# A change to a kernel

A Trainium2 kernel in Tile. Each change is traced through the code before it is run; then its result is given, and at the end why.

## The inputs

From the reference program:

~~~python
D_MODEL = 1024
BATCH = 1
SEQ = 512
DEPTH = 1
D_BRANCH = 512
N_BRANCHES = 3
EPS = 1e-6
GMLP_CHUNK = 128
GMLP_GROUPS = 4
GMLP_GDIM = D_BRANCH // GMLP_GROUPS
GLA_HEADS = 4
GLA_DK = D_BRANCH // 2 // GLA_HEADS
GLA_DV = D_BRANCH // GLA_HEADS
GLA_GATE_RANK = 16
GLA_GATE_TAU = 16.0
GLA_CHUNK = 64
DSA_HEADS = 4
DSA_HDIM = D_BRANCH // DSA_HEADS
DSA_IDX_HEADS = 4
DSA_IDX_DIM = 64
DSA_QBLOCK = 128
DSA_TOPK_MAX = 256
N_BUCKETS = 32
MAX_DISTANCE = 128
N_GROUPS = 4
EXPERTS_PER_GROUP = 4
N_EXPERTS = N_GROUPS * EXPERTS_PER_GROUP
D_EXPERT = 256
TOPK_IN_GROUP = 2
IN_SIZES = (
    D_BRANCH, D_BRANCH,
    GLA_HEADS * GLA_DK, GLA_HEADS * GLA_DK,
    GLA_HEADS * GLA_DV, GLA_HEADS * GLA_DV,
    GLA_GATE_RANK,
    DSA_HEADS * DSA_HDIM, DSA_HEADS * DSA_HDIM, DSA_HEADS * DSA_HDIM,
    DSA_IDX_HEADS * DSA_IDX_DIM, DSA_IDX_DIM, DSA_IDX_HEADS,
    N_BRANCHES * D_MODEL,
)
N_IN = sum(IN_SIZES)
kernel_name = "hybrid_gmlp_gla_dsa_hier_moe"
~~~

The reference program's inputs, by name, type and shape:

~~~text
x: float32 [1, 512, 1024]
c: float32 [1, 1024]
w_mod: float32 [1, 1024, 6144]
b_mod: float32 [1, 6144]
g_norm1: float32 [1, 1024]
g_norm2: float32 [1, 1024]
w_in: float32 [1, 1024, 7508]
gmlp_ln_g: float32 [1, 512]
gmlp_ln_b: float32 [1, 512]
gmlp_w_s: float32 [1, 4, 128, 128]
gmlp_b_s: float32 [1, 4, 128]
gla_w_gate2: float32 [1, 16, 256]
gla_b_gate: float32 [1, 256]
gla_norm_g: float32 [1, 128]
dsa_qnorm_g: float32 [1, 128]
dsa_knorm_g: float32 [1, 128]
rel_bias: float32 [32, 4]
w_branch: float32 [1, 3, 512, 1024]
b_branch_gate: float32 [1, 3, 1024]
w_out: float32 [1, 1024, 1024]
w_group: float32 [1, 1024, 4]
b_group: float32 [1, 4]
w_router: float32 [1, 1024, 16]
b_router: float32 [1, 16]
w_exp_gate: float32 [1, 16, 1024, 256]
w_exp_up: float32 [1, 16, 1024, 256]
w_exp_down: float32 [1, 16, 256, 1024]
~~~

## The kernel

This version passes the check below. Parts that the changes do not touch are left out, as marked.

~~~python
import math
from contextlib import ExitStack
from types import SimpleNamespace
import numpy as np
import concourse.bass as bass
import concourse.tile as tile
from concourse import mybir
from concourse.bass import ds
from concourse._compat import with_exitstack
FT = mybir.dt.float32
FR = mybir.dt.float32r
I32 = mybir.dt.int32
AF = mybir.ActivationFunctionType
OP = mybir.AluOpType
AX = mybir.AxisListType
# ... lines 16 to 26 left out
COLS = {"au": 0, "av": 512, "gq": 1024, "gk": 1280, "gv": 1536, "gr": 2048, "lr": 2560, "dq": 2576,
        "dk": 3088, "dv": 3600, "iq": 4112, "ik": 4368, "iw": 4432, "ga": 4436}
TOK = [n + str(i) for n in ("gv", "gr", "av", "dq", "dk", "dv") for i in range(2)]
C_IOTA, C_TOK, C_KC, C_KT, C_KE, C_KO, C_LST = 0, 128, 132, 180, 228, 276, 324
C_END = 452
PRE = 4
# ... lines 33 to 48 left out
def constants():
# ... lines 50 to 82 left out
    oh = (np.arange(32)[:, None] == bucket[::-1][None, :]).astype(np.float32)
    return np.eye(128, dtype=np.float32), c, neg, oh, tl
def lay_out(a):
# ... lines 86 to 93 left out
    for n in TILES_T:
        if n == "sp":
            blocks[n] = sp
        else:
            c0 = COLS[n[:2]] + 128 * int(n[2:])
# ... lines 99 to 101 left out
    for n in TOK:
        c0 = COLS[n[:2]] + 256 * int(n[2:])
# ... lines 104 to 106 left out
    bm = f["b_mod"][0]
# ... lines 108 to 130 left out
PV_G1, PV_SH, PV_SC, PV_BG, PV_Q, PV_K, PV_C, PV_G2 = 0, 8, 16, 24, 48, 49, 50, 58
def bcast(ap, n, off=0, p=128):
    return bass.AP(tensor=ap.tensor, offset=ap.offset + off, ap=[[0, p], [1, n]])
# ... lines 134 to 142 left out
        for _, n, g in due:
# ... lines 144 to 151 left out
def trunk(ctx: ExitStack, tc: tile.TileContext, I, out, dbg=None):
# ... lines 153 to 157 left out
    V, A, G, T, SY = nc.vector, nc.scalar, nc.gpsimd, nc.tensor, nc.sync
    consts = ctx.enter_context(tc.tile_pool(name="consts", bufs=1))
    dram = ctx.enter_context(tc.tile_pool(name="dram", bufs=1, space=DRAM))
    pmm = ctx.enter_context(tc.tile_pool(name="pmm", bufs=3, space=PSUM))
    pms = ctx.enter_context(tc.tile_pool(name="pms", bufs=5, space=PSUM))
    sm = ctx.enter_context(tc.tile_pool(name="sm", bufs=2))
    ph1 = ExitStack()
    def pool(name, st=ph1, bufs=1, side="left"):
        return st.enter_context(tc.tile_pool(name=name, bufs=bufs, side=side, reuse_waits="tile"))
# ... lines 167 to 169 left out
    wps = ExitStack()
# ... lines 171 to 176 left out
    BUFS = {"Y": 2, "YB": 2, "MG": 2, "T1": 1, "T2": 1, "T3": 1, "E": 2}
    def bank(name="ms"):
        return (pmm if name == "mm" else pms).tile([128, 512], FT, name="bank_" + name)
    def sml(name="s"):
        return sp_.tile([128, 512], FT, name=name, tag="s")
    def big(tag, name, dt=FT, n=2048):
        return {"Y": mp, "YB": mp, "T1": bp, "T2": bp}.get(tag, bt_).tile([128, n], dt, name=name, tag=tag, bufs=BUFS[tag])
    def pair(tag, name):
        return [big(tag, name + x, FR).rearrange("p (k t) -> p k t", k=4) for x in "hl"]
    def mm3(o, l, r, first, last, order=((0, 0), (0, 1), (1, 0))):
# ... lines 187 to 192 left out
    def split(hi, lo, src, eng=None, scale=None):
        if scale is None:
            A.activation(hi, src, AF.Copy)
            (eng or V).tensor_tensor(lo, src, hi.bitcast(FT), OP.subtract)
        else:
            A.activation(hi, src, AF.Copy, scale=scale)
            V.scalar_tensor_tensor(lo, src, scale, hi.bitcast(FT), OP.mult, OP.subtract)
    ident = consts.tile([128, 128], FT, name="ident")
    pv = consts.tile([128, 66], FT, name="pv")
# ... lines 202 to 204 left out
    ones_c = consts.tile([128, 128], FR, name="ones_c")
# ... lines 206 to 223 left out
    def split_unit(raw, k, hl=None, eng=None):
# ... lines 225 to 235 left out
        {"V": V, "G": G}[eng].tensor_tensor(fu[i][1], first_raw[i], fu[i][0].bitcast(FT), OP.subtract)
# ... lines 237 to 261 left out
    def x_t(ti, dcs=range(7)):
# ... lines 263 to 302 left out
        {"V": V, "G": G}[eng].tensor_tensor(hT[1][:, dc], hf_.pop(dc), hT[0][:, dc].bitcast(FT), OP.subtract)
# ... lines 304 to 315 left out
        for _ in range(n):
# ... lines 317 to 348 left out
    mod_d = dram.tile([2, 1024], FT, name="mod_d")
    wv = Weave()
    R = SimpleNamespace()
# ... lines 352 to 354 left out
        for _ in range(min(n, len(bg))):
# ... lines 356 to 404 left out
    def job_m(name, evac, hl=None):
# ... lines 406 to 429 left out
    def indexer():
# ... lines 431 to 454 left out
        for ti in range(NT):
# ... lines 456 to 459 left out
        lst = []
        for ti in (1, 2, 3):
# ... lines 462 to 487 left out
        for r, _, f in sorted(lst, key=lambda a: (a[0], a[1])):
# ... lines 489 to 498 left out
        SY.dma_start(m_d, bass.AP(tensor=u_d.tensor, offset=u_d.offset, ap=[[0, 128], [640, 4], [1, 640]]))
    gqk_t = big("T1", "gqkT").rearrange("p (a h t) -> p a h t", a=2, h=2)
    st = {}
# ... lines 502 to 524 left out
    def gla():
        ghl, gv, sg, yb = st["ghl"], st["gv"], st["sg"], st["yb"]
        P = c1.tile([128, 2, 256], FT, name="P")
# ... lines 528 to 675 left out
    def gmlp_ln():
# ... lines 677 to 689 left out
        rv = sm.tile([128, 4], FT, name="lrs", bufs=1)
        for ti in range(NT):
# ... lines 692 to 696 left out
        for ti in range(NT):
# ... lines 698 to 814 left out
    def qk_norm(qr, nm, i, j):
        dst = st["qT" if nm == "dq" else "kT"]
        sq = sml("sq")
        qr4 = qr.rearrange("p (a c) -> p a c", a=4)
        G.tensor_tensor(sq, qr, qr, OP.mult)
# ... lines 820 to 822 left out
        V.tensor_reduce(s4, sq.rearrange("p (a c) -> p a c", a=4), AX.X, OP.add)
        rsqrt(r4, s4, 1.0 / 128, 4)
        V.tensor_tensor(qr4, qr4, r4[:, :, None].to_broadcast([128, 4, 128]), OP.mult)
# ... lines 826 to 831 left out
        if nm == "dq":
            A.activation(o, pi, AF.Copy, scale=gqk)
        else:
            A.activation(o, pi, AF.Copy)
    def mod_unit(hf, kt, q):
        def fn(raw):
            if (kt, q) == (0, 0):
                st["acc", hf] = big("E", "acc")
            st["accn", hf] = st.get(("accn", hf), 0) + 1
            acc = st["acc", hf]
            c = slice(1024 * q, 1024 * q + 1024)
# ... lines 843 to 847 left out
    def mod_rows(hf):
        while st.get(("accn", hf), 0) < 16:
            yield 1
        acc = st["acc", hf]
        o = st["mod", hf] = big("T3" if hf else "E", "modb")
        hl = []
        def halves(j):
# ... lines 855 to 857 left out
            h = [sp_.tile([128, 512], FR, name="acc" + x, tag="s") for x in "hl"]
            A.activation(h[0], c, AF.Copy)
            G.tensor_tensor(h[1], c, h[0].bitcast(FT), OP.subtract)
            hl.append(h)
# ... lines 862 to 864 left out
        for j in range(4):
            s = slice(j * 512, (j + 1) * 512)
            halves(j + 2)
            gain = hf == 1 and j < 2
            bm = acc[:, s] if gain else o[:, s]
            A.dma_start(bm, bcast(I["b_mod"], 512, off=2048 * (hf + 1) + j * 512))
            if gain:
                A.dma_start(o[:, s], bcast(I["g_norm2"], 512, off=512 * j))
            b = bank()
            for i in range(2):
                T.matmul(b, ones_c, hl[j][i], start=i == 0, stop=i == 1)
            yield 1
            V.tensor_tensor(bm, b, bm, OP.add)
# ... lines 878 to 889 stand in the diff
        V.tensor_copy(R.tok, tk[:, :, None].to_broadcast([128, 4, 4]))
        for i in (0, 3):
            G.tensor_copy(R.tw[:, :, :, i], tk[:, None, :].to_broadcast([128, 16, 4]))
# ... lines 893 to 899 stand in the diff
        t2 = sml("shr")
        V.tensor_reduce(t2[:, 0:27], t.rearrange("p k n -> p n k"), AX.X, OP.add)
        yield 2
        b = bank()
        T.matmul(b[:, 0:27], ones_c.bitcast(FT), t2[:, 0:27], start=True, stop=True)
        yield 1
        V.tensor_tensor(R.brb, R.brb, b[:, 0:27], OP.add)
    mods = [(hf, kt, q) for hf in (1, 0) for kt in range(8) for q in range(2)]
    def some_mods(n):
        for _ in range(min(n, len(mods))):
            m = mods.pop(0)
            job_a(*m, mod_unit(*m))
    for nm in ("dq", "dk"):
        for i in range(2):
            def ev(b, j, i=i, nm=nm):
                qr = sml("qr")
                A.activation(qr, b.rearrange("p t c -> p (t c)"), AF.Copy)
                wv.start(qk_norm(qr, nm, i, j), 1)
            job_m(f"{nm}{i}", ev)
            if (nm, i) == ("dk", 0):
                def f():
                    while not st.get("gla_done"):
# ... lines 922 to 926 left out
    for i in range(2):
        def ev(b, j, i=i):
            A.activation(st["dv"][:, 2 * j:2 * j + 2, i * 256:(i + 1) * 256], b, AF.Copy)
        job_m(f"dv{i}", ev)
        some_mods(MODS[2])
    def attend(h, ti):
        wd = 128 * (ti + 1)
        qT, kT, dv = st["qT"], st["kT"], st["dv"]
        if ti == 0:
            bt = sml("bt")
            SY.dma_start(bt, bass.AP(tensor=m_d.tensor, offset=m_d.offset + h * 640 + 127, ap=[[4 * 640 - 1, 128], [1, 512]]))
# ... lines 938 to 943 left out
        L = sml("L")
        V.scalar_tensor_tensor(L[:, 0:wd], b[:, 0:wd], 128 ** -0.5, bt[:, 384 - 128 * ti:512], OP.mult, OP.add)
        mx, nm, z, rz = [sm.tile([128, 1], FT, name=n, bufs=3) for n in ("mx", "nmx", "z", "rz")]
# ... lines 947 to 949 left out
        A.activation(L[:, 0:wd], L[:, 0:wd], AF.Exp, bias=nm, accum_out=z)
# ... lines 951 to 956 left out
        pT = sml("pT")
        A.activation(pT[:, 0:wd], pt[:, 0:wd], AF.Copy)
# ... lines 959 to 990 left out
    RAWS = ["E"] + ["X"] * 5 + ["MG", "MG", "T1", "T2"]
    NRAW = 2 * len(RAWS) + 2
    raws, ids, duo = {}, {}, {}
    wset = lambda e: e if e <= EX else e - 1
    EX, GL = 6, 13
# ... lines 996 to 1000 left out
    for e in range(16):
        nxt = [(e + 1, 0), (e + 1, 1)] if e < 15 else []
        SEQ += ([(e, 2), (e, 3)] + nxt if e == PRE - 1 else nxt + [(e, 2), (e, 3)]) + [(e, 4), (e, 5)]
    AT = {x: j for j, x in enumerate(SEQ)}
    held = []
    def load_raw(j, hold=False, eng=SY):
        if j >= 96:
            return
        if hold:
            held.append(j)
            return
        e, i = SEQ[j]
        if e >= PRE:
            if e not in ids:
                v = R.ex_i if e == EX else R.perm[:, e - PRE:e - PRE + 1]
                ids[e] = nc.sync.value_load(v[0:1], min_val=0, max_val=15)
            e = ids[e]
        if j >= NRAW:
            raws[j] = raws[j - NRAW]
            if j % 2 == 0:
                duo[j] = duo[j - NRAW]
        elif j % 2:
            raws[j] = raws[j - 1, 1]
        else:
            k = RAWS[j // 2] if j < 2 * len(RAWS) else "P"
            t = {"X": lambda: R.rawx.tile([128, 2048], FT, name="raw_x"),
                 "P": lambda: R.ep.tile([128, 2048], FT, name="raw_p", bufs=1)}.get(k, lambda: big(k, "raw_e"))()
            raws[j], raws[j, 1] = t[:, 0:1024], t[:, 1024:2048]
            duo[j] = t
        hf = i // 2 if i < 4 else i - 4
        if eng is SY and HOLD_FROM <= j < HOLD_TO:
            SY.value_load(raws[j - AHEAD][0:1, 0:1].bitcast(I32))
        eng.dma_start(raws[j], expert_src(e, i % 2 if i < 4 else 2)[:, hf * 1024:hf * 1024 + 1024])
    def load_x():
        st["x1"] = [big(t, "x1").rearrange("p (t c) -> p t c", t=2) for t in ("T1", "T2")]
        for j in range(2):
            SY.dma_start(st["x1"][j], I["x"][256 * j:256 * j + 256].rearrange("(t p) d -> p t d", p=128))
    def f():
        while not st.get("att_done"):
            wv.tick()
        st["mgs"] = [[big(t, "mgs", FR).rearrange("p (k t) -> p k t", k=4) for t in r] for r in (("Y", "Y"), ("YB", "YB"))]
# ... lines 1042 to 1045 left out
    branch(2)
    def f():
        for i in range(2):
            dump(f"mg{i}", st["mg"][i])
        hps.close()
        rp = pool("rp", ctx, side="right")
# ... lines 1052 to 1058 stand in the diff
        G.memset(R.EL, OFF)
        G.memset(R.MT, OFF)
        A.dma_start(R.wrs, I["wr"].rearrange("(k p) n -> p k n", p=128))
# ... lines 1062 to 1068 stand in the diff
    jobs.insert(len(jobs) - 1, f)
    h2_d = dram.tile([512, 1024], FT, name="h2_d")
    X1 = lambda t: st["x1"][t // 2][:, t % 2]
    xT, part = {}, [0] * 4
    def out_evac(t, c0, n, b):
        c = slice(c0, c0 + n)
        u = sml("mx1")[:, 0:n]
        V.tensor_tensor(u, b, st["mod", 0][:, c], OP.mult)
        V.tensor_tensor(X1(t)[:, c], X1(t)[:, c], u, OP.add)
        sq = sml("sq2")[:, 0:n]
        A.activation(sq, X1(t)[:, c], AF.Square, scale=1.0 / 32, accum_out=R.ssp[:, t, part[t]:part[t] + 1])
        part[t] += 1
    def x1_t(t, c0, n, eng=None):
        b = bank()
        for i in range(0, n, 128):
            T.transpose(b[:, i:i + 128], X1(t)[:, c0 + i:c0 + i + 128], ident)
        d = sml("x1T")
        if eng is None:
            A.activation(d[:, 0:n], b[:, 0:n], AF.Copy)
        else:
# ... lines 1089 to 1102 stand in the diff
    def norm2(t):
# ... lines 1104 to 1144 stand in the diff
        ng = R.nmem[:, ts, 16:20]
        V.tensor_tensor(ng, r[:, :, 0:4], lg[:, :, 0:4], OP.is_equal)
        for t in pair_:
            V.scalar_tensor_tensor(R.EL[:, t, 0:16].rearrange("p (g e) -> p g e", g=4), ng[:, t - t0, :, None].to_broadcast([128, 4, 4]), NEG,
                                   R.LG[:, t, 11:27].rearrange("p (g e) -> p g e", g=4), OP.mult, OP.add)
        m8 = R.sm2.tile([128, 2, 8], FT, name="rt_8")
        for t in pair_:
            V.max(m8[:, t - t0], R.EL[:, t, 0:16])
        V.tensor_copy(m2[:, :, 0:2], m8[:, :, 0:2])
        r2 = R.sm2.tile([128, 2, 22], FT, name="rt_r")
        for t in pair_:
            V.match_replace(r2[:, t - t0], R.MT[:, 1, t], R.EL[:, t], -OFF)
        V.tensor_tensor(R.mem[:, ts, 16:20], r[:, :, 0:4], lg[:, :, 0:4], OP.not_equal)
        V.tensor_tensor(R.mem[:, ts, 0:16], r2[:, :, 0:16], el[:, :, 0:16], OP.not_equal)
        V.tensor_tensor(R.nmem[:, ts, 0:16], r2[:, :, 0:16], el[:, :, 0:16], OP.is_equal)
    def weights():
        e16, e4, z = R.e16, R.e4, R.z
        V.tensor_tensor(e16, R.EL[:, :, 0:16], R.MT[:, 1, :, 0:1].to_broadcast([128, 4, 16]), OP.subtract)
        V.tensor_tensor(e4, R.LG[:, :, 0:4], R.MT[:, 0, :, 0:1].to_broadcast([128, 4, 4]), OP.subtract)
        A.activation(e16, e16, AF.Exp)
        A.activation(e4, e4, AF.Exp)
        V.tensor_tensor(e16, e16, R.mem[:, :, 0:16].bitcast(FT), OP.mult)
        V.tensor_reduce(z[:, 0], e16, AX.X, OP.add)
        V.tensor_reduce(z[:, 1], e4, AX.X, OP.add)
        V.tensor_tensor(z[:, 0], z[:, 0], z[:, 1], OP.mult)
        V.reciprocal(z[:, 0], z[:, 0])
        V.tensor_tensor(R.PC[:, 0:16, 5:9].rearrange("p e t -> p t e"), e16, z[:, 0, :, None].to_broadcast([128, 4, 16]), OP.mult)
    def tile_chain(t):
        x1_t(t, 512, 512)
        norm_pre(t)
# ... lines 1175 to 1193 stand in the diff
        for q in range(2):
            u = ("w", I["w_out"].rearrange("(k p) n -> p k n", p=128)[:, 4 * q:4 * q + 4, g * 256:g * 256 + 256], 4)
            us_o += add_units([u])
    ob = {}
    def out_mm(t, g, kts):
        if (t, g) not in ob:
            ob[t, g] = bank("mm")
# ... lines 1201 to 1203 left out
    def half_t(t):
        x1_t(t, 0, 512)
        yield 2
        logits(t, range(4))
    def f():
# ... lines 1209 to 1211 left out
        for t, g in seq:
            parts = {(0, 0): [[(0, k7)]], (1, 0): [[(1, k7), (0, (7,)), (1, (7,))]]}.get((t, g), [[(t, range(4))], [(t, range(4, 8))]] if g > 1 else [[(t, range(8))]])
# ... lines 1214 to 1217 left out
                chunk(us_o[:2 * g + 2], go)
            for t_ in {(0, 0): (), (1, 0): (0, 1)}.get((t, g), (t,)):
                if (t_, g) == (3, 3):
                    norm_pre(3)
                out_evac(t_, 256 * g, 256, ob[t_, g][:, 0:256])
            if g == 1:
# ... lines 1224 to 1234 stand in the diff
    prefetch(1, 3)
# ... lines 1236 to 1247 stand in the diff
    gp = pool("gp", es, bufs=5)
    ep = R.ep = pool("ep", es, bufs=2)
    wfull = {}
    def native(w):
        return (0, 1) if w == 0 else (1,)
    def native_dn(w):
        return (0, 1) if w == 0 else ()
    def w_units(w):
# ... lines 1256 to 1259 left out
        def gu_unit(q, i):
            hf = q // 2
            if hf in nat:
                if i == 0:
                    t = duo[AT[w, 2 * hf]].rearrange("p (i k c) -> p k i c", i=2, k=4)
                    gu.append([t[:, 2 * (q % 2):2 * (q % 2) + 2]])
                return
            if len(gu) == q:
                gu.append([gp.tile([128, 2, 512], FR, name="gu" + x) for x in "hl"])
            c = slice(i * 256, i * 256 + 256)
            j = 2 * hf + i
            split(gu[q][0][:, :, c], gu[q][1][:, :, c], r(j)[:, 2 * (q % 2):2 * (q % 2) + 2])
            if q % 2:
                load_raw(AT[w, j] + NRAW, hold="placed" not in st)
        def dn_unit(q):
# ... lines 1275 to 1277 left out
            if w == 15:
                dn.append([gp.tile([128, 2, 512], FR, name="gu" + x).rearrange("p k c -> p (k c)") for x in "hl"])
            else:
                dn.append([ep.tile([128, 1024], FR, name=f"dn{x}{q}", bufs=1) for x in "hl"])
            split(dn[q][0], dn[q][1], r(4 + q))
        return [lambda q=q, i=i: gu_unit(q, i) for q in range(4) for i in range(2)] + [lambda q=q: dn_unit(q) for q in range(2)]
    def used(e):
        w = wset(e)
        if e == EX:
            return
        for hf in native(w):
            for i in range(2):
                load_raw(AT[w, 2 * hf + i] + NRAW, hold="placed" not in st)
        for q in range(2):
            if q not in native_dn(w):
# ... lines 1293 to 1301 stand in the diff
        oh_[e] = oh
    def slot_rows(e, b=None):
        if b is None:
# ... lines 1305 to 1315 stand in the diff
        for ti in range(NT):
            T.matmul(b[:, 0:4], oh[:, ti], twe[:, ti], start=ti == 0, stop=ti == 3)
        wsl = R.sm2.tile([128, 2], FT, name="wsl", bufs=8)
        V.tensor_copy(wsl, b[:, 1:3])
        V.tensor_tensor(wsl[:, 0:1], wsl[:, 0:1], wsl[:, 1:2], OP.add)
# ... lines 1321 to 1338 stand in the diff
        X = X_.pop(e)
        XT_[e] = []
        for hf in range(2):
            nat = hf in native(wset(e))
            XT = [ep.tile([128, 4, 128], FT, name="XTf", bufs=2)] if nat else [ep.tile([128, 4, 128], FR, name="XT" + x, bufs=2) for x in "hl"]
            b = bank()
            for k in range(4):
                T.transpose(b[:, k * 128:(k + 1) * 128], X[:, 4 * hf + k::8], ident)
            b = b.rearrange("p (k t) -> p k t", k=4)
            if nat:
                A.activation(XT[0], b, AF.Copy)
            else:
                split(XT[0], XT[1], b)
            XT_[e].append(XT)
    gb = {}
    def gate_up(e, kts):
        if e not in gb:
            gb[e] = bank("mm")
        for kt in kts:
            x, w = XT_[e][kt // 4], wfull[wset(e)][0][kt // 2]
            if len(w) == 1:
                T.matmul(gb[e], x[0][:, kt % 4], w[0][:, kt % 2], start=kt == 0, stop=kt == 7)
            else:
                mm3(gb[e], [t[:, kt % 4] for t in x], [t[:, kt % 2] for t in w], kt == 0, kt == 7)
# ... lines 1363 to 1372 stand in the diff
        for k in range(2):
            T.transpose(b[:, k * 128:(k + 1) * 128], act[:, k:256:2], ident)
        nat = native_dn(wset(e))
        b = b[:, 0:256].rearrange("p (k t) -> p k t", k=2)
        if len(nat) < 2:
            aT = [sp_.tile([128, 512], FR, name="aT", tag="s")[:, 0:256].rearrange("p (k t) -> p k t", k=2) for _ in range(2)]
            if nat:
                q = 1 - nat[0]
                split(aT[0][:, q], aT[1][:, q], b[:, q])
            else:
                split(aT[0], aT[1], b)
        if nat:
            aF = sml("aF")[:, 0:256].rearrange("p (k t) -> p k t", k=2)
            A.activation(aF, b, AF.Copy)
        aT_[e] = [[aF[:, k]] if k in nat else [t[:, k] for t in aT] for k in range(2)]
    def down(e, js=(0, 1)):
# ... lines 1389 to 1441 stand in the diff
        del held[:n]
    gs, gn = R.gs[:, 0], R.gs[:, 1]
    iota = lambda n, o=0: R.cst[:, C_IOTA + o:C_IOTA + o + n]
    def hi_lo(dst, src):
        V.tensor_copy(dst[..., 0], src)
        V.tensor_tensor(dst[..., 1], src, dst[..., 0].bitcast(FT), OP.subtract)
    def lightest():
        t3 = R.sm2.tile([128, 3], FT, name="g_t", bufs=1)
        m1 = R.sm2.tile([128, 1], FT, name="g_m", bufs=1)
        V.scalar_tensor_tensor(t3, R.PC[:, 17:20, 4], 4.0, iota(3), OP.mult, OP.add)
        V.tensor_reduce(m1, t3, AX.X, OP.min)
        V.tensor_scalar(gs, t3, m1, None, OP.is_equal)
        V.tensor_scalar(gn, gs, -1.0, 1.0, OP.mult, OP.add)
        t = R.sm2.tile([128, 2, 4, 10], FT, name="pl_t", bufs=1)
        g4 = lambda g: R.PC[:, 4 * g:4 * g + 4]
        for i in range(2):
            V.tensor_scalar(t[:, i], g4(2), gs[:, 2 * i:2 * i + 1], None, OP.mult)
# ... lines 1459 to 1486 stand in the diff
        sl, k2, s16, m = t("ksl", 48), t("kk2", 48), t("ks16", 16), t("km", 16, 9)
        V.tensor_reduce(mx, R.key, AX.X, OP.max)
        V.tensor_scalar(sl, R.key, mx, None, OP.is_equal)
        V.tensor_tensor(k2, sl, R.cst[:, C_KE:C_KE + 48], OP.mult)
        V.tensor_reduce(ee, k2, AX.X, OP.add)
        V.tensor_copy(R.ex_i, ee)
        V.tensor_reduce(s16, sl.rearrange("p (e c) -> p e c", c=3), AX.X, OP.add)
        V.tensor_tensor(k2, sl, R.cst[:, C_KO:C_KO + 48], OP.mult)
        V.tensor_reduce(oo, k2, AX.X, OP.add)
        V.tensor_tensor(m, R.PC[:, 0:16, 0:9], s16[:, :, None].to_broadcast([128, 16, 9]), OP.mult)
        V.tensor_reduce(R.eb[:, 0:9], m.rearrange("p e k -> p k e"), AX.X, OP.add)
        V.tensor_scalar(R.posx, R.eb[:, 0:4], oo, None, OP.subtract)
        hi_lo(R.twx[:, :, 1:3], R.eb[:, 5:9])
        V.tensor_scalar(k2, sl, -1.0, 1.0, OP.mult, OP.add)
        V.tensor_tensor(R.key, R.key, k2, OP.mult)
    def overflow():
        t = lambda n, *k: R.sm2.tile([128] + list(k), FT, name=n, bufs=1)
        k6, s6, n5, mx = t("k_6", 6), t("k_s6", 6), t("k_n5", 5), t("k_mx", 1)
        m6, a5, b5 = t("k_m6", 6, 10), t("k_a5", 5, 10), t("k_b5", 5, 10)
        P6, P5 = R.PP[:, 2:8], R.PP[:, 3:8]
        V.scalar_tensor_tensor(k6, P6[:, :, 4], 128.0, iota(6, 1), OP.is_gt, OP.mult)
        V.tensor_scalar(k6[:, 0:1], k6[:, 0:1], 0.5, None, OP.max)
        V.tensor_reduce(mx, k6, AX.X, OP.max)
        V.tensor_scalar(s6, k6, mx, None, OP.is_equal)
        yield
        V.tensor_tensor(m6, P6, s6[:, :, None].to_broadcast([128, 6, 10]), OP.mult)
        V.tensor_reduce(R.eb, m6.rearrange("p e k -> p k e"), AX.X, OP.add)
        V.tensor_copy(R.ex_i, R.eb[:, 9:10])
        V.tensor_scalar(R.posx, R.eb[:, 0:4], 128.0, None, OP.subtract)
        yield
        hi_lo(R.twx[:, :, 1:3], R.eb[:, 5:9])
        V.tensor_scalar(n5, s6[:, 1:6], -1.0, 1.0, OP.mult, OP.add)
        V.tensor_tensor(b5, P6[:, None, 0].to_broadcast([128, 5, 10]), s6[:, 1:6, None].to_broadcast([128, 5, 10]), OP.mult)
        V.tensor_tensor(a5, P5, n5[:, :, None].to_broadcast([128, 5, 10]), OP.mult)
# ... lines 1521 to 1523 left out
        hi_lo(R.tw[:, 7:12, :, 1:3], P5[:, :, 5:9])
        yield
        s16 = t("k_s16", 16)
        V.tensor_scalar(s16, iota(16), R.eb[:, 9:10], None, OP.is_equal)
        V.tensor_scalar(s16, s16, -1.0, 1.0, OP.mult, OP.add)
        V.tensor_scalar(R.PL, R.PC[:, 4:8], gs[:, 0:1], None, OP.mult)
        V.tensor_scalar(R.posL, R.PC[:, 17, 0:4], gs[:, 0:1], None, OP.mult)
        for g in (2, 3):
            V.scalar_tensor_tensor(R.PL, R.PC[:, 4 * g:4 * g + 4], gs[:, g - 1:g], R.PL, OP.mult, OP.add)
            V.scalar_tensor_tensor(R.posL, R.PC[:, 16 + g, 0:4], gs[:, g - 1:g], R.posL, OP.mult, OP.add)
        V.tensor_copy(R.perm[:, 8:12], R.PL[:, :, 9])
        yield
        hi_lo(R.twL.rearrange("p t e i -> p e t i"), R.PL[:, :, 5:9])
        yield
        pw = t("k_pw", 3, 4, 5)
        for g in (1, 2, 3):
            V.tensor_scalar(pw[:, g - 1], R.PC[:, None, 16 + g, 0:5].to_broadcast([128, 4, 5]), gs[:, g - 1:g], None, OP.mult)
        yield
# ... lines 1542 to 1547 stand in the diff
        V.tensor_tensor(k3[:, :, 0], k3[:, :, 0], s16, OP.mult)
        yield
        V.tensor_reduce(mx, R.key, AX.X, OP.add)
# ... lines 1551 to 1612 stand in the diff
    act_t(e - 1)
    for d in U[4:8]:
        d()
    gate_up(e, (2, 3))
    down(e - 1, (0,))
    DN[0]()
    gate_up(e, range(4, 8))
    DN[1]()
# ... lines 1621 to 1629 left out
    def expert(rv):
        raw = []
        for i in range(3):
            raw.append(lp.tile([128, 2048], FT, name=f"raw{i}"))
            SY.dma_start(raw[i], expert_src(rv, i))
        oh = lp.tile([128, 4, 128], FR, name="oh")
        V.tensor_tensor(oh, R.cst[:, None, C_IOTA:C_IOTA + 128].to_broadcast([128, 4, 128]),
                        R.posx[:, :, None].to_broadcast([128, 4, 128]), OP.is_equal)
        b = bank()
        for ti in range(NT):
            T.matmul(b[:, 0:4], oh[:, ti], R.twx[:, ti], start=ti == 0, stop=ti == 3)
        idx = lp.tile([128, 1], I32, name="idx")
        V.tensor_copy(idx, b[:, 0:1])
# ... lines 1643 to 1645 left out
        X = lp.tile([128, 1024], FT, name="X")
        G.indirect_dma_start(X, None, h2_d, bass.IndirectOffsetOnAxis(idx[:, 0:1], 0))
        gu = [lp.tile([128, 8, 512], FR, name="gu" + x) for x in "hl"]
        dn = [lp.tile([128, 2, 1024], FR, name="dn" + x) for x in "hl"]
        XT = [lp.tile([128, 8, 128], FR, name="XT" + x) for x in "hl"]
        for i in range(2):
            c = slice(i * 256, i * 256 + 256)
            split(gu[0][:, :, c], gu[1][:, :, c], raw[i].rearrange("p (k c) -> p k c", k=8))
        split(dn[0], dn[1], raw[2].rearrange("p (k c) -> p k c", k=2))
        for hf in range(2):
            b = bank()
            for k in range(4):
                T.transpose(b[:, k * 128:(k + 1) * 128], X[:, 4 * hf + k::8], ident)
            s = slice(4 * hf, 4 * hf + 4)
            split(XT[0][:, s], XT[1][:, s], b.rearrange("p (k t) -> p k t", k=4))
        b = bank("mm")
        for kt in range(8):
            mm3(b, [x[:, kt] for x in XT], [g[:, kt] for g in gu], kt == 0, kt == 7)
# ... lines 1664 to 1669 left out
        aT = [lp.tile([128, 2, 128], FR, name="aT" + x) for x in "hl"]
        split(aT[0], aT[1], b[:, 0:256].rearrange("p (k t) -> p k t", k=2))
        y = lp.tile([128, 1024], FT, name="y")
        for j in range(2):
            b = bank("mm")
# ... lines 1675 to 1677 left out
            V.scalar_tensor_tensor(y[:, c], b, wsl[:, 0:1], st["mod", 1][:, 1024 + 512 * j:1536 + 512 * j], OP.mult, OP.mult)
# ... lines 1679 to 1694 left out
~~~

## The check

Each version is built for the chip and then run in the instruction-level simulator with its race detector on. The run must end, and the outputs must be finite and agree with the reference within bounds. A version can fail by a data race, a semaphore race, a deadlock, NaN or inf, wrong values, a read of memory that it has not written, or a refusal by the build. The simulator fills memory that was never written with NaN and refuses most reads of bytes that still belong to an earlier tile. Tile gives a tile its slot at its first write; tiles of one tag take their slots in the order in which the code first writes them, while other ready work may be reordered; a deadlock over slots is found when the kernel is built.

## Change 1, to the kernel above

~~~diff
--- before.py
+++ after.py
@@ -878,12 +878,13 @@
             if gain:
                 V.scalar_tensor_tensor(o[:, s], bm, 1.0, o[:, s], OP.add, OP.mult)
             if hf == (j < 2):
-                A.dma_start(mod_d[1 - hf:2 - hf, 512 * (j % 2):512 * (j % 2) + 512], bm[0:1])
+                A.dma_start(mod_d[1 - hf:2 - hf, 512 * (j % 2):512 * (j % 2) + 512], (o[:, s] if gain else bm)[0:1])
             yield 1
     def router_consts():
         lst = sml("lst")[:, 0:128]
         A.dma_start(lst, I["cst"][:, C_LST:C_END])
         A.dma_start(R.mcol, mod_d.rearrange("a (k p) -> p a k", p=128))
+        A.dma_start(R.mcolx, mod_d.rearrange("a (p k) -> p a k", k=8))
         yield 5
         V.tensor_copy(R.lst, lst)
         tk = R.cst[:, C_TOK:C_TOK + 4]
@@ -893,7 +894,6 @@
             G.tensor_copy(R.twx[:, :, i], tk)
         G.tensor_copy(R.PC[:, :, 9], R.cst[:, C_IOTA:C_IOTA + 20])
         G.memset(R.PC[:, 16:20, 5:9], 0.0)
-        V.scalar_tensor_tensor(R.mcol[:, 0], R.mcol[:, 0], 1.0, pv[:, PV_G2:PV_G2 + 8], OP.add, OP.mult)
         t = sml("shw")[:, 0:216].rearrange("p (k n) -> p k n", k=8)
         V.tensor_tensor(t, R.wrs, R.mcol[:, 1, :, None].to_broadcast([128, 8, 27]), OP.mult)
         V.tensor_tensor(R.wrs, R.wrs, R.mcol[:, 0, :, None].to_broadcast([128, 8, 27]), OP.mult)
@@ -1052,7 +1052,7 @@
         R.sm2 = pool("sm2", ctx, 2, side="right")
         for n, shp, dt in (("cst", [C_LST], FT), ("wrs", [8, 27], FT), ("brb", [27], FT), ("ex_i", [1], I32), ("ssp", [4, 4], FT), ("ssum", [4], FT),
                            ("rs2", [4], FT), ("LG", [4, 27], FT), ("EL", [4, 22], FT), ("MT", [2, 4, 8], FT),
-                           ("mem", [4, 20], FR), ("lst", [128], FR), ("tok", [4, 4], FR), ("e16", [4, 16], FT), ("e4", [4, 4], FT), ("z", [2, 4], FT), ("nmem", [4, 20], FT), ("mcol", [2, 8], FT), ("PC", [20, 10], FT), ("PP", [8, 10], FT), ("PL", [4, 10], FT),
+                           ("mem", [4, 20], FR), ("lst", [128], FR), ("tok", [4, 4], FR), ("e16", [4, 16], FT), ("e4", [4, 4], FT), ("z", [2, 4], FT), ("nmem", [4, 20], FT), ("mcol", [2, 8], FT), ("mcolx", [2, 8], FT), ("gm", [4, 2], FR), ("pen", [4], FT), ("p0", [4], FT), ("tw0", [4, 4, 2], FR), ("PC", [20, 10], FT), ("PP", [8, 10], FT), ("PL", [4, 10], FT),
                            ("tw", [16, 4, 4], FR), ("twx", [4, 4], FR), ("posx", [4], FT), ("eb", [10], FT), ("perm", [12], I32), ("key", [48], FT), ("pa", [4, 20], FT),
                            ("gs", [2, 3], FT), ("posL", [4], FT), ("twL", [4, 4, 2], FR), ("nov_i", [1], I32)):
             setattr(R, n, rp.tile([128] + shp, dt, name=n))
@@ -1062,7 +1062,6 @@
         A.dma_start(R.brb, bcast(I["br"], 27))
         A.dma_start(R.cst, I["cst"][:, 0:C_LST])
         wv.start(router_consts(), 1)
-        R.xg = pool("xgp", wps).tile([128, 1024], FT, name="xg")
         R.rawx = pool("rawx", ctx, bufs=5, side="right")
         for j in range(4):
             load_raw(j)
@@ -1089,14 +1088,12 @@
             eng.tensor_copy(d[:, 0:n], b[:, 0:n])
         for i in range(0, n, 128):
             xT[t, (c0 + i) // 128] = d[:, i:i + 128]
-    def logits(t, ks, last=7, b=None):
+    def logits(t, ks, b=None):
         b = b or bank()
         for k in ks:
             T.matmul(b[:, 0:27], xT.pop((t, k)), R.wrs[:, k], start=k in (0, 4), stop=k in (3, 7))
         if 3 in ks:
             V.tensor_copy(R.LG[:, t], b[:, 0:27])
-        elif 7 in ks:
-            V.tensor_tensor(R.LG[:, t], R.LG[:, t], b[:, 0:27], OP.add)
         return b
     def norm_pre(t):
         V.tensor_reduce(R.ssum[:, t:t + 1], R.ssp[:, t, 0:3], AX.X, OP.add)
@@ -1104,41 +1101,42 @@
         s = R.sm2.tile([128, 1], FT, name="ms2")
         V.scalar_tensor_tensor(s, R.ssp[:, t, 3:4], EPS, R.ssum[:, t:t + 1], OP.add, OP.add)
         G.tensor_tensor(R.rs2[:, t:t + 1], s, mhalf[:, 0:1], OP.pow)
-    def norm_lg(t):
+    def norm_lg(t, b):
         V.scalar_tensor_tensor(R.LG[:, t], R.LG[:, t], R.rs2[:, t:t + 1], R.brb, OP.mult, OP.add)
-    def h2_gain(t, c0, n):
-        c = slice(c0, c0 + n)
-        G.tensor_tensor(R.xg[:, c], X1(t)[:, c], st["mod", 1][:, c], OP.mult)
-    def h2_rows(t, hf, mode):
+        V.scalar_tensor_tensor(R.LG[:, t], b[:, 0:27], R.rs2[:, t:t + 1], R.LG[:, t], OP.mult, OP.add)
+    def h2_rows(t, hf):
         s = slice(hf * 512, hf * 512 + 512)
-        s2 = slice(1024 + hf * 512, 1024 + hf * 512 + 512)
         h2 = sml("h2")
-        rs, sh = R.rs2[:, t:t + 1], st["mod", 0][:, s2]
-        if mode[0] == "V":
-            V.scalar_tensor_tensor(h2, X1(t)[:, s], rs, st["mod", 1][:, s], OP.mult, OP.mult)
-        elif mode == "A":
-            A.activation(h2, X1(t)[:, s], AF.Copy, scale=rs)
-            G.tensor_tensor(h2, h2, st["mod", 1][:, s], OP.mult)
-        elif mode == "gA":
-            A.activation(h2, R.xg[:, s], AF.Copy, scale=rs)
-        if mode == "gV":
-            V.scalar_tensor_tensor(h2, R.xg[:, s], rs, sh, OP.mult, OP.add)
-        else:
-            def end(eng=G):
-                eng.tensor_tensor(h2, h2, sh, OP.add)
-                SY.dma_start(h2_d[t * 128:(t + 1) * 128, s], h2)
-            if mode == "VV":
-                return lambda: end(V)
-            end()
-            return
+        V.scalar_tensor_tensor(h2, X1(t)[:, s], R.rs2[:, t:t + 1], st["mod", 1][:, s], OP.mult, OP.mult)
+        V.tensor_tensor(h2, h2, st["mod", 0][:, 1024 + hf * 512:1536 + hf * 512], OP.add)
         SY.dma_start(h2_d[t * 128:(t + 1) * 128, s], h2)
+    def group(t):
+        m1 = R.MT[:, 0, t, 0:1]
+        V.tensor_reduce(m1, R.LG[:, t, 0:4], AX.X, OP.max)
+        V.tensor_tensor(R.gm[:, t], R.LG[:, t, 0:2], m1.to_broadcast([128, 2]), OP.is_equal)
+        V.tensor_scalar(R.pen[:, t:t + 1], R.gm[:, t, 0:1].bitcast(FT), -1024.0, 1024.0, OP.mult, OP.add)
+    def group_ranks(t):
+        if t == 0:
+            st["rg"] = bank()
+            st["oh0"] = sml("oh0").rearrange("p (t j) -> p t j", t=4)
+        for tj in range(t + 1):
+            T.matmul(st["rg"][:, 2 * t:2 * t + 2], R.lst if tj == t else ones_c, R.gm[:, tj], start=tj == 0, stop=tj == t)
+    def group_hot(t):
+        p0 = R.p0[:, t:t + 1]
+        V.tensor_tensor(p0, st["rg"][:, 2 * t:2 * t + 1], R.pen[:, t:t + 1], OP.add)
+        V.tensor_scalar(st["oh0"][:, t], R.cst[:, C_IOTA:C_IOTA + 128], p0, R.rs2[:, t:t + 1], OP.is_equal, OP.mult)
+    def gather(t, ks=range(8)):
+        if "X0" not in st:
+            st["X0"] = [bank(), bank()]
+        for k in ks:
+            T.matmul(st["X0"][k // 4][:, (k % 4) * 128:(k % 4) * 128 + 128], X1(t)[:, k::8], st["oh0"][:, t],
+                     start=t == 0 and k % 4 == 0, stop=t == 3 and k % 4 == 3)
     def out_rows(t):
         SY.dma_start(out[t * 128:(t + 1) * 128], X1(t))
     def route(t0):
         ts = slice(t0, t0 + 2)
         pair_ = range(t0, t0 + 2)
         lg, el, m1, m2 = R.LG[:, ts], R.EL[:, ts], R.MT[:, 0, ts], R.MT[:, 1, ts]
-        V.tensor_reduce(m1[:, :, 0:1], lg[:, :, 0:4], AX.X, OP.max)
         r = R.sm2.tile([128, 2, 11], FT, name="rt_g")
         for t in pair_:
             V.match_replace(r[:, t - t0], R.MT[:, 0, t], R.LG[:, t, 0:11], -OFF)
@@ -1175,19 +1173,18 @@
         norm2(t)
         out_rows(t)
         yield 2 if t < 2 else 1
-        logits(t, range(4, 8))
-        norm_lg(t)
-        if t == 1:
-            route(0)
+        norm_lg(t, logits(t, range(4, 8)))
+        group(t)
         yield 1
-        h2_rows(t, 1, "A" if t < 1 else "V")
+        group_ranks(t)
         if t < 2:
-            h2_rows(t, 0, "V")
-        else:
-            st["h2"] = h2_rows(t, 0, "VV")
+            h2_rows(t, 1)
+            yield 1
+        group_hot(t)
+        if t < 2:
+            h2_rows(t, 0)
     def last_half():
         x1_t(3, 512, 256)
-        h2_gain(3, 512, 256)
         yield 1
     us_o = []
     for g in range(4):
@@ -1224,11 +1221,11 @@
                 wv.start(half_t(t), 1)
             elif g == 3 and t < 3:
                 wv.start(tile_chain(t), 1)
-            if (t, g) == (2, 2):
-                h2_gain(3, 0, 512)
             if (t, g) == (3, 2):
                 wv.start(last_half(), 1)
-            for j in {(3, 1): (2,), (0, 2): (3,), (1, 2): (4,), (0, 3): (5,), (1, 3): (6,), (2, 2): (7,), (3, 2): (8,)}.get((t, g), ()):
+                route(0)
+                gather(0)
+            for j in {(3, 1): (2,), (0, 2): (3,), (1, 2): (4,), (0, 3): (5,), (1, 3): (6,), (2, 2): (7,)}.get((t, g), ()):
                 load_raw(2 * j)
                 load_raw(2 * j + 1)
     job_f(f)
@@ -1236,12 +1233,7 @@
     load_consts()
     prefetch(3, 5, 3)
     go_all()
-    def busy(n):
-        for _ in range(n):
-            T.matmul(wb, ones_c, ones_c[:, None, :].to_broadcast([128, 4, 128]), start=True, stop=True)
-    wb = bank("mm")
     lb = logits(3, (4, 5))
-    busy(3)
     wv.drain()
     wps.close()
     es = ExitStack()
@@ -1293,9 +1285,12 @@
                 load_raw(AT[w, 4 + q] + NRAW)
     oh_, X_, wsl_, idx_, XT_, act_, aT_, yb_ = {}, {}, {}, {}, {}, {}, {}, {}
     NE = 17
-    def one_hot(e, po=None):
-        if po is None:
-            po = R.PC[:, e, 0:4] if e < PRE else R.eb[:, 0:4] if e == EX else R.posx if e == EX + 1 else R.posL if e == GL else R.PP[:, wset(e) - PRE, 0:4]
+    GR0 = range(4)
+    shared = lambda e: e in GR0 or e >= GL
+    first = lambda e: not shared(e) or e in (0, GL)
+    last = lambda e: not shared(e) or e in (GR0[-1], NE - 1)
+    def one_hot(e):
+        po = R.PC[:, 16, 0:4] if e == 0 else R.eb[:, 0:4] if e == EX else R.posx if e == EX + 1 else R.posL if e == GL else R.PP[:, wset(e) - PRE, 0:4]
         oh = sp_.tile([128, 512], FR, name="oh", tag="s").rearrange("p (t j) -> p t j", t=4)
         V.tensor_tensor(oh, R.cst[:, None, C_IOTA:C_IOTA + 128].to_broadcast([128, 4, 128]),
                         po[:, :, None].to_broadcast([128, 4, 128]), OP.is_equal)
@@ -1305,11 +1300,11 @@
             b = bank()
             for ti in range(NT):
                 T.matmul(b[:, 0:4], oh_[e][:, ti], R.tok[:, ti], start=ti == 0, stop=ti == 3)
-        idx = R.sm2.tile([128, 1], I32, name="idx", bufs=8)
+        idx = idx_[e] = R.sm2.tile([128, 1], I32, name="idx", bufs=8)
         V.tensor_copy(idx, b[:, 0:1])
-        X = st["mod", 1][:, 0:1024] if e % 2 else ep.tile([128, 1024], FT, name="X", bufs=1)
-        G.indirect_dma_start(X, None, h2_d, bass.IndirectOffsetOnAxis(idx[:, 0:1], 0))
-        X_[e], idx_[e] = X, idx
+        if e:
+            X = X_[e] = st["mod", 1][:, 0:1024] if e % 2 else ep.tile([128, 1024], FT, name="X", bufs=1)
+            G.indirect_dma_start(X, None, h2_d, bass.IndirectOffsetOnAxis(idx[:, 0:1], 0))
     def slot_w(e):
         twe = R.twx if e in (EX, EX + 1) else R.tw[:, wset(e)]
         b, oh = bank(), oh_.pop(e)
@@ -1321,18 +1316,31 @@
         wsl_[e] = wsl
         return b
     def slots(e):
-        if e < GL:
+        if not shared(e):
             slot_rows(e, slot_w(e))
             return
         slot_rows(e)
         b, oh = bank(), oh_.pop(e)
         for ti in range(NT):
-            T.matmul(b[:, 0:8], oh[:, ti], R.twL[:, ti], start=ti == 0, stop=ti == 3)
+            T.matmul(b[:, 0:8], oh[:, ti], (R.twL if e else R.tw0)[:, ti], start=ti == 0, stop=ti == 3)
         w8 = R.sm2.tile([128, 4, 2], FT, name="w8", bufs=1)
         V.tensor_copy(w8, b[:, 0:8].rearrange("p (e i) -> p e i", e=4))
         V.tensor_tensor(w8[:, :, 0], w8[:, :, 0], w8[:, :, 1], OP.add)
-        wsl_[GL] = w8
+        wsl_[e] = w8
+    def x_group():
+        XT = [ep.tile([128, 4, 128], FT, name="XTf", bufs=2) for _ in range(2)]
+        for k in range(8):
+            A.activation(XT[k // 4][:, k % 4], st["X0"][k // 4][:, (k % 4) * 128:(k % 4) * 128 + 128], AF.Identity,
+                         bias=R.mcolx[:, 1, k:k + 1], scale=R.mcolx[:, 0, k:k + 1])
+        XT_[0] = [[x] for x in XT]
+    def x_halves():
+        XT = [ep.tile([128, 4, 128], FR, name="XT" + x, bufs=2) for x in "hl"]
+        split(XT[0], XT[1], XT_[0][0][0])
+        for e in GR0[1:]:
+            XT_[e] = [XT, XT_[0][1]]
     def x_rows(e):
+        if e in GR0:
+            return
         if e > GL:
             XT_[e] = XT_[GL]
             return
@@ -1363,10 +1371,11 @@
     def activate(e):
         b, act = gb.pop(e), sml("act")
         A.activation(act[:, 0:256], b[:, 0:256], AF.Silu)
-        if e < GL:
+        if not shared(e):
             V.tensor_tensor(act[:, 0:256], act[:, 0:256], b[:, 256:512], OP.mult)
         else:
-            V.scalar_tensor_tensor(act[:, 0:256], act[:, 0:256], wsl_[GL][:, e - GL, 0:1], b[:, 256:512], OP.mult, OP.mult)
+            e0 = GL if e >= GL else 0
+            V.scalar_tensor_tensor(act[:, 0:256], act[:, 0:256], wsl_[e0][:, e - e0, 0:1], b[:, 256:512], OP.mult, OP.mult)
         act_[e] = act
     def act_t(e):
         b, act = bank(), act_.pop(e)
@@ -1389,53 +1398,55 @@
         dn, aT = wfull[wset(e)][1], aT_[e]
         y = st["mod", 0][:, 1024 * (min(e, GL) % 2):1024 * (min(e, GL) % 2) + 1024]
         for j in js:
-            if e <= GL:
+            if first(e):
                 yb_[j] = bank()
             b = yb_[j]
             c = slice(j * 512, j * 512 + 512)
             for k in range(2):
-                s0, s1 = e <= GL and k == 0, (e < GL or e == NE - 1) and k == 1
+                s0, s1 = first(e) and k == 0, last(e) and k == 1
                 if len(dn[k]) == 1:
                     T.matmul(b, aT[k][0], dn[k][0][:, c], start=s0, stop=s1)
                 else:
                     mm3(b, aT[k], [x[:, c] for x in dn[k]], s0, s1)
             g = st["mod", 1][:, 1024 + 512 * j:1536 + 512 * j]
-            if e < GL:
+            if not shared(e):
                 V.scalar_tensor_tensor(y[:, c], b, wsl_[e][:, 0:1], g, OP.mult, OP.mult)
-            elif e == NE - 1:
+            elif last(e):
                 V.tensor_tensor(y[:, c], b, g, OP.mult)
         if e != EX and js[-1] == 1:
             for q in native_dn(wset(e)):
                 load_raw(AT[wset(e), 4 + q] + NRAW)
-        if GL <= e < NE - 1:
-            return
-        e = min(e, GL)
-        G.indirect_dma_start(out, bass.IndirectOffsetOnAxis(idx_[e][:, 0:1], 0), y, None, compute_op=OP.add)
+        if last(e):
+            i = idx_[GL if e >= GL else 0 if e in GR0 else e]
+            G.indirect_dma_start(out, bass.IndirectOffsetOnAxis(i[:, 0:1], 0), y, None, compute_op=OP.add)
     U = w_units(0)
-    x1_t(3, 768, 256)
-    busy(3)
-    norm2(3)
-    st.pop("h2")()
-    h2_rows(3, 0, "gV")
-    out_rows(3)
-    h2_gain(3, 768, 256)
-    logits(3, (6, 7), b=lb)
-    norm_lg(3)
-    rb, cb = bank(), bank()
+    rb = bank("mm")
+    cb = rb[:, 80:100]
     def ranks(tm):
         for tj in tm:
             for ti in range(tj, 4):
-                T.matmul(rb[:, ti * 20:(ti + 1) * 20], R.lst if ti == tj else ones_c, R.mem[:, tj], start=tj == ti == 0, stop=tj == 3)
-            T.matmul(cb[:, 0:20], ones_c, R.mem[:, tj], start=tj == 0, stop=tj == 3)
-    h2_rows(3, 1, "gA")
-    U[0]()
+                T.matmul(rb[:, ti * 20:(ti + 1) * 20], R.lst if ti == tj else ones_c, R.mem[:, tj], start=tj == ti == 0, stop=False)
+            T.matmul(cb, ones_c, R.mem[:, tj], start=False, stop=tj == 3)
+    gather(1, range(5))
+    x1_t(3, 768, 256)
+    norm2(3)
+    gather(1, range(5, 8))
+    logits(3, (6, 7), b=lb)
+    norm_lg(3, lb)
+    group(3)
+    ranks((0, 1))
+    gather(2, range(3))
+    group_ranks(3)
+    group_hot(3)
+    gather(2, range(3, 8))
+    gather(3)
+    x_group()
+    out_rows(3)
+    for u in U:
+        u()
+    for j in (16, 17, 20, 21):
+        load_raw(j)
     route(2)
-    U[2]()
-    ranks((0, 1))
-    busy(10)
-    ranks((2, 3))
-    busy(8)
-    load_raw(18)
     def flush(n):
         for j in held[:n]:
             load_raw(j, eng=A if SEQ[j][0] < PRE else SY)
@@ -1459,28 +1470,14 @@
         for i in range(2):
             V.scalar_tensor_tensor(R.PP[:, 4 * i:4 * i + 4], g4(1 + 2 * i), gn[:, 2 * i:2 * i + 1], t[:, i], OP.mult, OP.add)
         V.tensor_copy(R.perm[:, 0:8], R.PP[:, :, 9])
-    tokb = R.cst[:, C_TOK:C_TOK + 4]
-    rv = rb[:, 0:80].rearrange("p (t e) -> p t e", t=4)
-    V.scalar_tensor_tensor(R.pa, rv, -2.0, tokb[:, :, None].to_broadcast([128, 4, 20]), OP.mult, OP.add)
-    V.tensor_tensor(R.pa, R.pa, cb[:, None, 0:20].to_broadcast([128, 4, 20]), OP.add)
-    V.tensor_tensor(R.pa, R.pa, R.nmem, OP.mult)
-    V.tensor_tensor(R.PC[:, :, 0:4].rearrange("p e t -> p t e"), R.pa, rv, OP.add)
-    U[4]()
-    one_hot(0)
-    U[1]()
-    slot_rows(0)
-    busy(5)
-    one_hot(1)
-    U[6]()
-    U[3]()
-    slot_rows(1)
-    SY.value_load(idx_[1][0:1, 0:1])
-    for j in range(19, NRAW):
-        load_raw(j)
-    V.tensor_copy(R.PC[:, :, 4], cb[:, 0:20])
-    one_hot(2)
-    busy(12)
-    weights()
+    def positions():
+        tokb = R.cst[:, C_TOK:C_TOK + 4]
+        rv = rb[:, 0:80].rearrange("p (t e) -> p t e", t=4)
+        V.scalar_tensor_tensor(R.pa, rv, -2.0, tokb[:, :, None].to_broadcast([128, 4, 20]), OP.mult, OP.add)
+        V.tensor_tensor(R.pa, R.pa, cb[:, None].to_broadcast([128, 4, 20]), OP.add)
+        V.tensor_tensor(R.pa, R.pa, R.nmem, OP.mult)
+        V.tensor_tensor(R.PC[:, :, 0:4].rearrange("p e t -> p t e"), R.pa, rv, OP.add)
+        V.tensor_copy(R.PC[:, :, 4], cb)
     def choose(tiles):
         t = lambda n, *k: tiles.tile([128] + list(k), FT, name=n, bufs=1)
         mx, ee, oo = t("kmx", 1), t("kee", 1), t("koo", 1)
@@ -1542,6 +1539,7 @@
         for g in (1, 2, 3):
             pg = R.PC[:, 4 * g:4 * g + 4, 0:5]
             V.scalar_tensor_tensor(pg, pg, gn[:, g - 1:g], pw[:, g - 1], OP.mult, OP.add)
+        V.tensor_copy(R.PC[:, 0:4, 0:5], R.PC[:, 16:17, 0:5].to_broadcast([128, 4, 5]))
         yield
         k3 = R.key.rearrange("p (e c) -> p e c", c=3)
         V.tensor_tensor(k3, R.PC[:, 0:16, 4:5].to_broadcast([128, 16, 3]), R.cst[:, C_KT:C_KT + 48].rearrange("p (e c) -> p e c", c=3), OP.is_gt)
@@ -1551,62 +1549,68 @@
         V.tensor_copy(R.nov_i, mx)
         V.tensor_tensor(R.key, R.key, R.cst[:, C_KC:C_KC + 48], OP.mult)
         yield
-    U[5]()
-    x_rows(0)
-    slot_rows(2)
-    lightest()
-    st["placed"] = True
-    flush(9)
-    U[7]()
-    hi_lo(R.tw[:, 0:4, :, 1:3], R.PC[:, 0:4, 5:9])
-    hi_lo(R.tw[:, 4:6, :, 1:3], R.PP[:, 0:2, 5:9])
     ov = overflow()
-    DN = U[8:]
-    none = [lambda: None] * 8
+    DN = []
+    none = [lambda: None] * 10
     for e in range(NE - 1):
         U = none if e == EX else w_units(wset(e + 1))
         gate_up(e, (0, 1))
         if e == 0:
-            one_hot(3)
-            flush(9)
+            x_halves()
         U[0]()
         U[1]()
-        next(ov, None)
+        if e == 0:
+            ranks((2, 3))
+            positions()
+            weights()
+        elif e > 1:
+            next(ov, None)
         gate_up(e, (2, 3))
         if e:
             act_t(e - 1)
+        if e == 0:
+            lightest()
+            st["placed"] = True
+            flush(9)
+            one_hot(0)
+            hi_lo(R.tw0.rearrange("p t e i -> p e t i"), R.PC[:, 0:4, 5:9])
         U[2]()
         U[3]()
-        if e < 1:
-            next(ov, None)
         x_rows(e + 1)
-        if e + 3 <= GL:
+        if e + 3 <= GL and e:
             slots(e + 3)
-        if e + 4 <= GL:
+        if e + 4 <= GL and e:
             one_hot(e + 4)
         gate_up(e, (4, 5))
+        if e == 0:
+            slots(0)
+            h2_rows(2, 0)
+            h2_rows(2, 1)
         if e < NE - 2:
             U[4]()
             U[5]()
         if e:
             down(e - 1)
-        else:
-            for i in range(3):
-                slot_w(i)
         for d in DN[:1]:
             d()
-        if e < 1:
-            next(ov, None)
         gate_up(e, (6, 7))
         activate(e)
+        if e == 0:
+            h2_rows(3, 0)
+            h2_rows(3, 1)
+            for j in (18, 19):
+                load_raw(j)
+            hi_lo(R.tw[:, 4:6, :, 1:3], R.PP[:, 0:2, 5:9])
+            one_hot(4)
         for d in DN[1:]:
             d()
         used(e)
         if e < NE - 2:
             U[6]()
             U[7]()
-        if e < 1:
-            next(ov, None)
+        if e == 1:
+            for _ in range(3):
+                next(ov)
         DN = U[8:]
     e = NE - 1
     gate_up(e, (0, 1))
~~~

### Trace

1. The diff in order.
 - mod_rows: `mod_d` now takes `o[:, s]` (the gained row) when `gain`; `mcolx` is loaded from `mod_d` with stride 8 per partition; the gain on `mcol` is removed.
 - New tiles in `rp`: `mcolx`, `gm`, `pen`, `p0`, `tw0`. `R.xg` is removed.
 - `logits` and `norm_lg`: the second half is read from PSUM by `norm_lg`.
 - `group`, `group_ranks`, `group_hot` and `gather` are new: bank `rg`, an "s" tile `oh0`, two banks `X0`.
 - `route(0)` moves to the end of (3,2); `gather(0)` is added there. `busy` is removed.
 - Group 0 (e 0..3) shares one slot order through `shared`, `first` and `last`. `x_group` and `x_halves` are new.
 - `rb` moves to an "mm" bank, with `cb` as columns 80..99 of it.
 - Expert loop: `ranks`, `positions`, `weights` and `lightest` move into e = 0. The `next(ov)` calls move from e = 0 to the end of e = 1.

2. The modulation columns. With hf = 1, j in 0, 1 the row is `o` after `V.scalar_tensor_tensor(o[:, s], bm, 1.0, o[:, s], OP.add, OP.mult)`, which is (1 + scale) times gain. That product is what the removed line formed on `mcol`. With hf = 0, j in 2, 3 the row is `bm`, the shift. `"a (p k) -> p a k"` gives partition p, column k the element 8p + k, which matches `X1(t)[:, k::8]`. The DMA source is one row of SBUF, and Tile orders the read of `mod_d` behind the writes. This closes.

3. The logits. `R.LG[:, t]` = first half; `norm_lg` forms LG*rs + brb, then b*rs + LG. For t = 3 the columns 4..7 gather in `lb`: k = 4 starts, k = 7 stops, split over two calls. One vector instruction has one PSUM input, as the Trainium skill asks ("PSUM — Partial Sum Buffer"). Correct.

4. PSUM flags. In `X0[0]`, t = 0, k = 0 starts and clears the written-bits of the whole bank; k = 1..3 find clear bits and overwrite; t = 1..3 accumulate. `X0[1]` starts at k = 4. `rg` restarts per t, but each group completes within its call, so clearing bits harms no open sum and the data of older columns stays. In `rb`, tj = ti = 0 starts once; `cb` with start=False finds clear bits at tj = 0 and overwrites, then adds. Sound, under the zero-region rule of the same page.

5. Bank counts. In `pms` (5): `rg`, two `X0` and `lb` are held together, leaving one, and `x1_t(3, 768, 256)` takes and frees it. `rg` ends at `group_hot(3)`, `X0` at `x_group`. In `pmm` (3): `rb` and `gb[0]` coexist at e = 0, and `rb` is freed after `positions()`. No cycle appears.

6. Does `route(0)` meet finished rows? Its inputs come from `group(0)` and `group(1)`. The load map before the change lists (0,3), (1,3), (2,2), (3,2) in that order. Chain 1 starts with delay 1 after (1,3), yields 2, then does logits and `group`. At two chunks per tile it reaches `group(1)` before `route(0)`. The `Weave` lines are left out; the printed delays fit.

7. Group 0 math. `pen` is 0 for members and 1024 otherwise, so `oh0` carries rs at the rank of a member. Empty slots become the shift only, and their weights are zero through `R.mem`. `one_hot(0)` uses `PC[:, 16]`, the same ranks. `w8` of `slots(0)` is read in `activate` for e = 0..3; the next `w8` is written at e = 10, behind those reads. `tw0` is written by `hi_lo` at e = 0 before `slots(0)`. Closed.

8. `h2_d`. Tiles 2 and 3 are stored at e = 0, and the first gather is `slots(4)` at e = 1. Raws 16, 17 (T1) follow the reads of X1(0), X1(1) in program order; 18, 19 (T2) follow `h2_rows(3, ...)`. Closed.

9. The schedule of `overflow()`. Segment 1: `k6`, `s6`. Segment 2: `R.eb`, `V.tensor_copy(R.ex_i, R.eb[:, 9:10])`, `R.posx`. Segment 3 begins with `twx`, `n5`, `b5` and `a5`. Before the change, e = 0 ran four segments. Now e = 0 runs none, and e = 1 runs three at the end. The consumers `one_hot(6)` at e = 2 (`eb`) and `one_hot(7)` at e = 3 (`posx`) come after. Does `R.ex_i` have an earlier reader?

10. `load_raw` reads it: `v = R.ex_i if e == EX else ...`, then `nc.sync.value_load(v[0:1], ...)`, when SEQ[j] names set 6. SEQ is counted by hand. The loop adds 16*4 + 15*2 = 94 entries and the limit is 96, so two entries precede it, set 0's first pair. Then (1,0),(1,1) are 2,3; (0,2..5) are 4..7; (2,0),(2,1) are 8,9; (1,2),(1,3) are 10,11; (1,4),(1,5) are 12,13; (3,0),(3,1) 14,15; (2,2..5) 16..19; (3,2),(3,3) 20,21; (4,0),(4,1) 22,23; (3,4),(3,5) 24,25; (5,0),(5,1) 26,27; (4,2..5) 28..31; (6,0),(6,1) are 32,33. NRAW = 2*10 + 2 = 22.

11. Who asks for 32? 32 − 22 = 10 = AT[1, 2]. `native(1)` is `(1,)`, so `gu_unit` returns early for hf = 1 and the request comes from `used(1)`: `load_raw(AT[w, 2 * hf + i] + NRAW, hold="placed" not in st)` with hf = 1, i = 0. "placed" was set at e = 0, so nothing is held. `e, i = SEQ[32]` gives e = 6, which is >= PRE and absent from `ids`, so `value_load(R.ex_i[0:1])` is issued there.

12. Order inside e = 1: `elif e > 1` gives no step of `ov`; then `used(e)`; then U[6], U[7]; only then `for _ in range(3): next(ov)`. So the read of `R.ex_i` is traced before `V.tensor_copy(R.ex_i, ...)`. Is there another writer? `choose` writes it only when called, and no printed line calls it before this point; the pool function memsets only `R.EL` and `R.MT`. Tile derives dependencies from the traced order, so it would order the later write behind this read, not the reverse.

13. Could sets 4, 5 and 7 share the fault? They read `R.perm[:, 0:8]`, written by `lightest()` at e = 0 before `flush(9)`. Only set 6 is exposed.

14. Weighing. The riskiest PSUM and slot changes close in steps 4, 5 and 7. The read of `R.ex_i` before any write is certain on every schedule, because it is fixed by program order. Filled with NaN bits, it would also be outside 0..15 as an expert index. The forecast is a read of never-written memory, at the first load of weight set 6.

Verdict before the run: it reads memory that it has not written, or goes out of bounds (chance of passing: 6 in 100).

### Result

The version read memory that it had not written, or went out of bounds.

~~~text
RuntimeError: Attempt to read data for sbuf tensor ex_i_4904 (id: 683) accessed memory that's potentially conflicting with
  - hTl_120 (line 251, id: 22)
~~~

## Trying a fix

Steps 10 to 12 found this fault. `ex_i_4904` is `R.ex_i`, read by `load_raw(32)` from `used(1)`; `hTl_120` is the earlier tile still owning those unwritten bytes. Segment 2 of `overflow()` must be traced before `used(1)`, so the three steps move ahead of it.

~~~diff
--- before.py
+++ after.py
@@ -1605,11 +1605,11 @@
         for d in DN[1:]:
             d()
+        if e == 1:
+            for _ in range(3):
+                next(ov)
         used(e)
         if e < NE - 2:
             U[6]()
             U[7]()
-        if e == 1:
-            for _ in range(3):
-                next(ov)
         DN = U[8:]
     e = NE - 1
~~~

`R.ex_i` is then written before its first `value_load`. The moved segments need only `R.PP` and `R.PC`, filled at e = 0, and take no "s" tile or bank. The sync queue waits for vector work traced earlier, so no cycle arises. `one_hot(5)` reads `PP[:, 1]`, outside `P6` and `P5`. The remaining risk is a second fault, hidden by the early stop, in the left-out lines or the values of group 0; a pass is likelier than not. Chance of passing: 80 in 100.

The patched version passed the check.

The pass confirms that with three segments ahead of `used(1)` the read of `R.ex_i` is accepted and the outputs agree; the patched version was not run on a chip. It cures the fault. "need only `R.PP` and `R.PC`" is false: their printed lines read `R.PP` and `iota`, from `R.cst`, not `R.PC`. That they take no "s" tile guesses at lines 1521 to 1523. Segment 3 gives up its place behind `used(1)`; the end of e = 0 is another place.

## Why change 1 failed

The rule comes from the check as stated: most reads of bytes that still belong to an earlier tile are refused, as this one was. The kernel before the change was protected by four `next(ov)` calls at e = 0, which put the write of `R.ex_i` ahead of `used(1)`.

A chip would be harmed too: the code fixes the order, so stale bytes would become the expert index of a weight load.

The trace in hindsight. The forecast was right. Step 12 decided it, on top of the count in steps 10 and 11, which holds, as do the four earlier segments of step 9. Step 1 says too broadly that `ranks` moves into e = 0: only `ranks((2, 3))` does, while `ranks((0, 1))` stays ahead of the loop. The forecast does not rest on it. In step 10 the two entries before the loop are inferred from the limit of 96, since the start of `SEQ` is in left-out lines.

Step 14, "Filled with NaN bits": the message says the bytes conflict with an earlier tile, so they held old data. Step 6 rested on the left-out `Weave` lines and the left-out `seq`; its order of `group(1)` before `route(0)` was a guess. The patched version keeps those lines, and its pass settles that doubt for the simulator. The claims of steps 5, 7 and 8 also concern lines that the patch leaves alone, and the pass bears them out in the same way.

To carry over. When a change moves the steps of a generator that writes a shared tile, find the first reader of the tile, here a prefetch found by slot arithmetic, and check that the step writing the tile is traced before it.
